# A change to a kernel

A Trainium2 kernel in raw Bass. Each change is traced through the code before it is run; then its result is given, and at the end why.

## The inputs

From the reference program:

~~~python
D_MODEL = 1024
BATCH = 1
SEQ = 256
DEPTH = 2
N_MIXERS = 2
DIFF_HEAD_DIM = 64
DIFF_HEADS = D_MODEL // (2 * DIFF_HEAD_DIM)
MOBA_HEAD_DIM = 64
MOBA_HEADS = D_MODEL // MOBA_HEAD_DIM
MOBA_BLOCK = 256
MOBA_TOPK = 3
Q_BLOCK = 128
MOBA_Q_CHUNK = 16
D_FF = 2816
N_EXPERTS = 8
TOP_K_EXPERTS = 2
D_EXPERT = 3584
NORM_EPS = 1e-6
SUBLN_EPS = 1e-5
N_DIFF_LAYERS = (DEPTH + 1) // 2
N_MOBA_LAYERS = DEPTH // 2
kernel_name = 'hybrid_diffattn_moba_moe_trunk'
_drawn_inputs = setup_inputs
def setup_inputs(seed: int = 0) -> dict:
    key = jax.random.key(seed)
    ks = jax.random.split(key, 18)
    D = D_MODEL
    nrm = jax.random.normal
    return {
        'x': nrm(ks[0], (BATCH, SEQ, D), jnp.float32),
        'norm_mix': 1.0 + 0.02 * nrm(ks[1], (DEPTH, D), jnp.float32),
        'norm_ffn': 1.0 + 0.02 * nrm(ks[2], (DEPTH, D), jnp.float32),
        'diff_w_qkv': nrm(ks[3], (N_DIFF_LAYERS, D, 3 * D), jnp.float32) * D ** -0.5,
        'diff_w_o': nrm(ks[4], (N_DIFF_LAYERS, D, D), jnp.float32) * D ** -0.5,
        'diff_lambda': 0.1 * nrm(ks[5], (N_DIFF_LAYERS, 4, DIFF_HEAD_DIM), jnp.float32),
        'diff_subln': 1.0 + 0.02 * nrm(ks[6], (N_DIFF_LAYERS, 2 * DIFF_HEAD_DIM), jnp.float32),
        'moba_w_qkv': nrm(ks[7], (N_MOBA_LAYERS, D, 3 * D), jnp.float32) * D ** -0.5,
        'moba_w_o': nrm(ks[8], (N_MOBA_LAYERS, D, D), jnp.float32) * D ** -0.5,
        'ffn_w_gate': nrm(ks[9], (N_DIFF_LAYERS, D, D_FF), jnp.float32) * D ** -0.5,
        'ffn_w_up': nrm(ks[10], (N_DIFF_LAYERS, D, D_FF), jnp.float32) * D ** -0.5,
        'ffn_w_down': nrm(ks[11], (N_DIFF_LAYERS, D_FF, D), jnp.float32) * D_FF ** -0.5,
        'moe_router': nrm(ks[12], (N_MOBA_LAYERS, D, N_EXPERTS), jnp.float32) * D ** -0.5,
        'moe_w_gate': nrm(ks[13], (N_MOBA_LAYERS, N_EXPERTS, D, D_EXPERT), jnp.float32) * D ** -0.5,
        'moe_w_up': nrm(ks[14], (N_MOBA_LAYERS, N_EXPERTS, D, D_EXPERT), jnp.float32) * D ** -0.5,
        'moe_w_down': nrm(ks[15], (N_MOBA_LAYERS, N_EXPERTS, D_EXPERT, D), jnp.float32) * D_EXPERT ** -0.5,
        'final_norm': 1.0 + 0.02 * nrm(ks[16], (D,), jnp.float32),
    }
def setup_inputs(seed=0):
    import zlib
    import numpy as np
    out = dict(_drawn_inputs(seed))
    spreads = {}
    factors = {}
    for name, (base, spread) in spreads.items():
        noise = np.random.default_rng([zlib.crc32(name.encode()), seed]).standard_normal(out[name].shape)
        drawn = base * np.exp(spread * noise) if base else spread * noise
        out[name] = __import__('jax').numpy.asarray(drawn.astype(out[name].dtype))
    for name, factor in factors.items():
        out[name] = (out[name] * factor).astype(out[name].dtype)
    return out
~~~

## The kernel

This version passes the check below. Parts that the changes do not touch are left out, as marked.

~~~python
import math
from contextlib import ExitStack
import numpy as np
import concourse.bass as bass
from concourse import mybir
F32 = mybir.dt.float32
F32R = mybir.dt.float32r
I32 = mybir.dt.int32
U32 = mybir.dt.uint32
ALU = mybir.AluOpType
ACT = mybir.ActivationFunctionType
AX = mybir.AxisListType
P = 128
GROUP = 512
RING = 7
HL = 6
AHEAD = 5
GS = 8
# ... lines 19 to 22 left out
def trunk(nc, x, norm_mix, norm_ffn, diff_w_qkv, diff_w_o, diff_lambda, diff_subln, moba_w_qkv, moba_w_o,
          ffn_w_gate, ffn_w_up, ffn_w_down, moe_router, moe_w_gate, moe_w_up, moe_w_down, final_norm, out):
    _, T, D = x.shape
    TB = T // P
    KD = D // P
    FF = ffn_w_gate.shape[2]
    E, DE = moe_w_gate.shape[1], moe_w_gate.shape[3]
    W = 512
# ... lines 31 to 33 left out
    PAIRS = D // P
    UNITS = PAIRS * TB
    EPS, SUB_EPS, SUB = 1e-6, 1e-5, 1.0 - (0.8 - 0.6 * math.exp(0.0))
    LAM_INIT = 0.8 - 0.6 * math.exp(0.0)
# ... lines 38 to 41 left out
    slots = []
    def cols(w, k, c, n):
        return w[0].rearrange("(k p) n -> p k n", p=P)[:, :, c:c + n]
    def rows(w, r, n):
        return w[0][r:r + n, :].rearrange("(g p) n -> p g n", p=P)
# ... lines 47 to 53 stand in the diff
            slots.append((rows(wo, r, W), GS))
        if layer == 0:
# ... lines 56 to 58 left out
            for c in range(NF + 1):
# ... lines 60 to 64 left out
                if c > 0:
                    down_slot[c - 1] = len(slots)
                    slots.append((rows(ffn_w_down, (c - 1) * W, width[c - 1]), width[c - 1] // P * D // GROUP))
# ... lines 68 to 73 stand in the diff
    dve_upto = [n - pool_upto[n] for n in range(NG + 1)]
    item_slots = [("gate", 0), ("up", 0)]
# ... lines 76 to 82 left out
    with ExitStack() as ctx:
        def sb(name, shape, dt=F32, stack=ctx):
            return stack.enter_context(nc.sbuf_tensor(name, shape, dt))
        def sem(name):
            return ctx.enter_context(nc.semaphore(name))
        ring = sb("ring", [P, RING, SLOT])
        whi = sb("whi", [P, HL, GROUP], F32R)
        wlo = sb("wlo", [P, HL, GROUP], F32R)
        xhi = sb("xhi", [P, KD, T], F32R)
        xlo = sb("xlo", [P, KD, T], F32R)
        res = sb("res", [P, TB, D])
        rowbuf = sb("rowbuf", [P, TB, D])
        rt = sb("rt", [P, KD, E])
        expert_no = sb("expert_no", [P, E])
        ident = sb("ident", [P, P])
        ones = sb("ones", [P, P])
        before = sb("before", [P, P])
        slotno = sb("slotno", [P, P])
        gain_rows = sb("gain_rows", [40, P])
        gain_cols = sb("gain_cols", [P, 40])
        small = sb("small", [P, 16])
        ssq = sb("ssq", [P, 5, TB])
        rstd = sb("rstd", [P, 5, TB])
        q_scale = sb("q_scale", [P, 2, PAIRS])
# ... lines 107 to 109 left out
        prob_inv = sb("prob_inv", [P, 2, UNITS, 2])
        mix = sb("mix", [P, UNITS])
        head_ssq = sb("head_ssq", [P, TB, PAIRS])
        head_rstd = sb("head_rstd", [P, TB, PAIRS])
        attn = ExitStack()
        qT = sb("qT", [P, PAIRS, T], F32, attn)
        kT = sb("kT", [P, PAIRS, T], F32, attn)
        val = sb("val", [P, TB, D], F32, attn)
        probs = sb("probs", [P, 2, 2, T], F32, attn)
        lam = probs[:, 0, 0, :].rearrange("p (a d) -> p a d", a=4)
        lam_prod = probs[:, 0, 1, 0:64]
        junk = sb("junk", [P, P], F32, attn)
        probsT = sb("probsT", [P, 2, 4, P], F32, attn)
# ... lines 123 to 125 left out
        gain = hid[:, :, :].rearrange("p b n -> p (b n)")
# ... lines 127 to 156 left out
        extra_f = sb("extra_f", [P, 4])
        extra = sb("extra", [P, 4], I32)
        psA = ctx.enter_context(nc.psum_tensor("psA", [P, 2, W], F32))
# ... lines 160 to 166 stand in the diff
        hi_done = sem("hi_done")
        lo_dve = sem("lo_dve")
        lo_pool = sem("lo_pool")
        group_used = sem("group_used")
        consts = sem("consts")
        ones_set = sem("ones_set")
        gains_T = sem("gains_T")
        gains_set = sem("gains_set")
        lam_exp = sem("lam_exp")
        lam_dot = sem("lam_dot")
        ssq_done = sem("ssq_done")
        rstd_done = sem("rstd_done")
        rows_done = sem("rows_done")
        turn_done = sem("turn_done")
        xhi_done = sem("xhi_done")
        xlo_done = sem("xlo_done")
        qkv_done = sem("qkv_done")
        score_done = sem("score_done")
        min_done = sem("min_done")
        exp_done = sem("exp_done")
        mixed = sem("mixed")
        probT_done = sem("probT_done")
        probT_out = sem("probT_out")
        pv_done = sem("pv_done")
        o_done = sem("o_done")
        o_ssq = sem("o_ssq")
# ... lines 193 to 224 left out
        m_hlo = sem("m_hlo")
# ... lines 226 to 231 stand in the diff
            return ring[:, s % RING, g * GROUP:(g + 1) * GROUP]
        def wait_group(eng, n):
            if by_pool[n]:
                eng.wait_ge(lo_pool, pool_upto[n + 1])
            else:
                eng.wait_ge(lo_dve, dve_upto[n + 1])
# ... lines 238 to 246 left out
        def wait_item_group(eng, i, m):
# ... lines 248 to 250 left out
            else:
# ... lines 252 to 262 stand in the diff
                    sp.wait_ge(lo_pool, pool_upto[n])
                dst = ring[:, s % RING, 0:groups * GROUP].rearrange("p (k n) -> p k n", n=src.shape[2])
                sp.dma_start(dst, src).then_inc(slot_full[s % RING], 16)
# ... lines 266 to 275 left out
            def item(e):
                for j, (kind, c) in enumerate(item_slots):
# ... lines 278 to 280 left out
                    else:
                        w = moe_w_gate if kind == "gate" else moe_w_up
                        src = w[0][e, :, c * W:(c + 1) * W].rearrange("(k p) n -> p k n", p=P)
# ... lines 284 to 293 left out
            for tb in range(TB):
                sp.wait_ge(out_rows, tb + 1)
                sp.dma_start(out[0, tb * P:(tb + 1) * P, :], rowbuf[:, tb, :]).then_inc(stored, 16)
# ... lines 297 to 307 stand in the diff
                    s, g = group_of[m]
                    if g == 0:
                        act.wait_ge(slot_full[s % RING], 16 * (s // RING + 1))
                    if m >= HL:
                        act.wait_ge(group_used, m - HL + 1)
                    nc.scalar.copy(whi[:, m % HL, :], ring_group(s, g)).then_inc(hi_done, 1)
                split[0] = max(split[0], min(n, NG))
            def square_sums(norm, arrived):
                for tb in range(TB):
# ... lines 317 to 336 stand in the diff
                keys = (u % TB + 1) * P
                if u >= 2:
# ... lines 339 to 386 stand in the diff
                square_sums(2 * layer + 1, lambda tb: (res_done, 2 * TB * layer + tb + 1))
                if layer == 0:
                    build(2)
                    for c in range(NF):
                        w = width[c]
                        split_to(first_group[gate_slot[c] + 1] + AHEAD)
                        act.wait_ge(group_used, first_group[gate_slot[c] + 1])
                        nc.scalar.activation(hid[:, :, 0:w], psA[:, :, 0:w], ACT.Silu).then_inc(silu_done, 1)
                        last = down_slot[c - 1] if c else up_slot[c]
# ... lines 396 to 450 left out
        def _(pool):
            links = [0]
            def link(ins):
                links[0] += 1
                ins.then_inc(chain_pool, 1)
                pool.wait_ge(chain_pool, links[0])
# ... lines 457 to 476 left out
            def halve_to(n):
                for m in range(halved[0], min(n, NG)):
                    if by_pool[m]:
                        s, g = group_of[m]
                        pool.wait_ge(hi_done, m + 1)
                        nc.gpsimd.tensor_tensor(wlo[:, m % HL, :], ring_group(s, g), f(whi[:, m % HL, :]),
                                                ALU.subtract).then_inc(lo_pool, 1)
                halved[0] = max(halved[0], min(n, NG))
            def root(norm):
                for tb in range(TB):
                    pool.wait_ge(ssq_done, TB * norm + tb + 1)
                    at = rstd[:, norm, tb:tb + 1]
# ... lines 489 to 496 stand in the diff
                nc.gpsimd.tensor_tensor(at, at, halfneg[:, 0:PAIRS], ALU.pow).then_inc(o_rstd, 1)
            halve_to(first_group[first_slot["ffn", 0]] + HL)
# ... lines 499 to 515 left out
        def _(dve):
            links = [0]
            def link(ins):
                links[0] += 1
                ins.then_inc(chain_dve, 1)
                dve.wait_ge(chain_dve, links[0])
            halved = [0]
            def halve_to(n):
                for m in range(halved[0], min(n, NG)):
                    if not by_pool[m]:
                        s, g = group_of[m]
                        dve.wait_ge(hi_done, m + 1)
# ... lines 528 to 557 stand in the diff
                keys = (u % TB + 1) * P
# ... lines 559 to 565 stand in the diff
                ins.then_inc(min_done, 1)
            def combine(u):
                keys = (u % TB + 1) * P
                dve.wait_ge(exp_done, u + 1)
                link(nc.vector.reciprocal(prob_inv[:, 0, u, :], prob_sum[:, 0, u, :]))
                link(nc.vector.tensor_scalar(mix[:, u:u + 1], prob_sum[:, 0, u, 0:1], prob_inv[:, 0, u, 1:2],
                                             small[:, 4:5], ALU.mult, ALU.mult))
# ... lines 573 to 604 stand in the diff
            for layer in range(2):
                for pair in range(PAIRS):
# ... lines 607 to 654 stand in the diff
                for tb, ps in enumerate((psA, psB)):
# ... lines 656 to 662 stand in the diff
                    halve_to(first_group[up_slot[c] + 1] + AHEAD)
                    dve.wait_ge(silu_done, c + 1)
                    dve.wait_ge(group_used, first_group[up_slot[c] + 1])
                    nc.vector.tensor_tensor(hid[:, :, 0:w], psB[:, :, 0:w], hid[:, :, 0:w], ALU.mult).then_inc(hid_done, 1)
                    last = down_slot[c - 1] if c else up_slot[c]
                    halve_to(first_group[last + 1] + AHEAD)
                    for q in range(w // (2 * P)):
                        dve.wait_ge(hhi_done, 2 * c + q + 1)
                        nc.vector.tensor_tensor(
                            hlo[:, 2 * q:2 * q + 2, :].rearrange("p k t -> p (k t)"), psB[:, q, :],
                            f(hhi[:, 2 * q:2 * q + 2, :]).rearrange("p k t -> p (k t)"), ALU.subtract).then_inc(hlo_done, 1)
                end = first_group[first_slot["qkv", 1]]
                halve_to(end + HL)
# ... lines 676 to 689 stand in the diff
            for tb in range(TB):
# ... lines 691 to 693 left out
            nc.vector.tensor_tensor(wtmp[:, 1, :], top[:, :, 1], top[:, :, 0], ALU.subtract).then_inc(wdiff, 1)
# ... lines 695 to 812 left out
            for tb in range(TB):
                dve.wait_ge(rstd_done, TB * 4 + tb + 1)
                nc.vector.scalar_tensor_tensor(out=rowbuf[:, tb, :], in0=res[:, tb, :], scalar=rstd[:, 4, tb:tb + 1],
                                               in1=gain, op0=ALU.mult, op1=ALU.mult).then_inc(out_rows, 1)
        @block.tensor
        def _(pe):
            mm = nc.tensor.matmul
            def three(ps, xh, xl, wh, wl, start, stop, shared=False):
# ... lines 821 to 829 stand in the diff
                        pe.wait_ge(rows_done, ROWS_BEFORE[b] + q // 2 + 1)
                    for tb in range(TB):
# ... lines 832 to 885 stand in the diff
                n, tb = UNITS * layer + u, u % TB
                if layer == 0:
# ... lines 888 to 948 stand in the diff
                for c in range(NF + 1):
# ... lines 950 to 1072 left out
~~~

## The check

Each version is built for the chip and then run in the instruction-level simulator with its race detector on. The run must end, and the outputs must be finite and agree with the reference within bounds. A version can fail by a data race, a semaphore race, a deadlock, NaN or inf, wrong values, a read of memory that it has not written, or a refusal by the build. The simulator fills memory that was never written with NaN and refuses most reads of bytes that still belong to an earlier tile.

## Change 1, to the kernel above

~~~diff
--- before.py
+++ after.py
@@ -47,7 +47,7 @@
     first_slot = {}
     for layer, (wqkv, wo) in enumerate(((diff_w_qkv, diff_w_o), (moba_w_qkv, moba_w_o))):
         first_slot["qkv", layer] = len(slots)
-        for c in (0, D, W, D + W, 2 * D, 2 * D + W):
+        for c in (0, D, 2 * D, W, D + W, 2 * D + W):
             slots.append((cols(wqkv, KD, c, W), GS))
         first_slot["wo", layer] = len(slots)
         for r in (0, W):
@@ -68,6 +68,15 @@
     NS = len(slots)
     first_group = [sum(g for _, g in slots[:s]) for s in range(NS + 1)]
     NG = first_group[NS]
+    STEPS = UNITS + 2
+    FILL = ([4, 4, 3, 3, 3, 3, 3, 2, 3, 3, 1, 0, 1, 1, 1, 1, 1, 0], [4, 4, 3, 3, 3, 3, 3, 2, 3, 3, 1, 0, 1, 1, 1, 1, 1, 1])
+    HALF_BUILD = 11
+    filled = [[first_group[first_slot["qkv", layer] + 2] + sum(FILL[layer][:t]) for t in range(STEPS + 1)]
+              for layer in range(2)]
+    ends = [[[s for s in range(first_slot["qkv", layer] + 2, first_slot["wo", layer])
+              if filled[layer][t] < first_group[s + 1] <= filled[layer][t + 1]] for t in range(STEPS)]
+            for layer in range(2)]
+    assert all(filled[layer][11] == first_group[first_slot["wo", layer]] for layer in range(2))
     group_of = [(s, g) for s in range(NS) for g in range(slots[s][1])]
     by_pool = [g % POOL_EVERY == POOL_EVERY - 1 for _, g in group_of]
     pool_upto = [sum(by_pool[:n]) for n in range(NG + 1)]
@@ -160,7 +169,8 @@
         psB = ctx.enter_context(nc.psum_tensor("psB", [P, 2, W], F32))
         psY = ctx.enter_context(nc.psum_tensor("psY", [P, 4, W], F32))
         x_in = sem("x_in")
-        small_in = sem("small_in")
+        gains_in = sem("gains_in")
+        lam_in = sem("lam_in")
         gain_in = sem("gain_in")
         router_in = sem("router_in")
         slot_full = [sem(f"slot_full{r}") for r in range(RING)]
@@ -226,6 +236,9 @@
         out_rows = sem("out_rows")
         stored = sem("stored")
         block = ctx.enter_context(nc.Block())
+        def repeat(ap, dim, n):
+            layout = [list(d) for d in ap.ap]
+            return bass.AP(ap.tensor, ap.offset, layout[:dim] + [[0, n]] + layout[dim:])
         def f(ap):
             return ap.bitcast(F32)
         def ring_group(s, g):
@@ -252,11 +265,23 @@
                 eng.wait_ge(lo_dve, i * (IG - IG // POOL_EVERY) + (dve_upto[NG] + m - pool_m + 1))
         BUILDS = [("norm", 0), ("attn", 0), ("norm", 1), ("norm", 2), ("attn", 1), ("norm", 3)]
         ROWS_BEFORE = [0, 2, 4, 6, None, 8]
+        GAIN_ROW = (0, 2 * KD, KD, 3 * KD)
         ROWS_GAINED = 11
+        def turned(b, q):
+            if BUILDS[b][0] == "norm":
+                return psY[:, q, :]
+            return psA[:, q, :] if q < 2 else psY[:, q - 2, :]
         @block.sync
         def _(sp):
-            sp.dma_start(res[:, :, :], x[0].rearrange("(b p) d -> p b d", p=P)).then_inc(x_in, 16)
+            for tb in range(TB):
+                sp.dma_start(res[:, tb, :], x[0, tb * P:(tb + 1) * P, :]).then_inc(x_in, 16)
+            sp.dma_start(gain_rows[0:2 * KD, :], norm_mix.rearrange("l (k p) -> (l k) p", p=P)).then_inc(gains_in, 16)
+            sp.dma_start(gain_rows[2 * KD:4 * KD, :], norm_ffn.rearrange("l (k p) -> (l k) p", p=P)).then_inc(gains_in, 16)
+            sp.dma_start(gain_rows[4 * KD:4 * KD + 1, :], diff_subln[:, :]).then_inc(gains_in, 16)
             for s, (src, groups) in enumerate(slots):
+                if s == 2:
+                    sp.dma_start(lam, diff_lambda[0].partition_broadcast(P)).then_inc(lam_in, 16)
+                    sp.dma_start(rt[:, :, :], moe_router[0].rearrange("(k p) e -> p k e", p=P)).then_inc(router_in, 16)
                 if s >= RING:
                     n = first_group[s - RING + 1]
                     sp.wait_ge(lo_dve, dve_upto[n])
@@ -297,11 +322,6 @@
             sp.wait_ge(stored, 16 * TB)
         @block.scalar
         def _(act):
-            for row, src in ((0, norm_mix[0]), (KD, norm_ffn[0]), (2 * KD, norm_mix[1]), (3 * KD, norm_ffn[1])):
-                act.dma_start(gain_rows[row:row + KD, :], src.rearrange("(k p) -> k p", p=P)).then_inc(small_in, 16)
-            act.dma_start(gain_rows[4 * KD:4 * KD + 1, :], diff_subln[:, :]).then_inc(small_in, 16)
-            act.dma_start(lam, diff_lambda[0].partition_broadcast(P)).then_inc(small_in, 16)
-            act.dma_start(rt[:, :, :], moe_router[0].rearrange("(k p) e -> p k e", p=P)).then_inc(router_in, 16)
             split = [0]
             def split_to(n):
                 for m in range(split[0], min(n, NG)):
@@ -317,20 +337,21 @@
                     act.wait_ge(*arrived(tb))
                     nc.scalar.activation(rowbuf[:, tb, :], res[:, tb, :], ACT.Square,
                                          accum_out=ssq[:, norm, tb:tb + 1]).then_inc(ssq_done, 1)
-            def build(b):
+            def build(b, first=0, last=KD // 2):
                 kind, j = BUILDS[b]
-                for q in range(KD // 2):
+                for q in range(first, last):
+                    bank = turned(b, q)
                     act.wait_ge(turn_done, 4 * b + q + 1)
                     if kind == "norm":
                         for k in range(2 * q, 2 * q + 2):
-                            col = (0, KD, 2 * KD, 3 * KD)[j] + k
-                            ins = nc.scalar.activation(xhi[:, k, :], psY[:, q, (k % 2) * T:(k % 2 + 1) * T], ACT.Copy,
+                            col = GAIN_ROW[j] + k
+                            ins = nc.scalar.activation(xhi[:, k, :], bank[:, (k % 2) * T:(k % 2 + 1) * T], ACT.Copy,
                                                        scale=gain_cols[:, col:col + 1])
                     elif j == 0:
-                        ins = nc.scalar.activation(xhi[:, 2 * q:2 * q + 2, :], psY[:, q, :], ACT.Copy,
+                        ins = nc.scalar.activation(xhi[:, 2 * q:2 * q + 2, :], bank, ACT.Copy,
                                                    scale=gain_cols[:, 4 * KD:4 * KD + 1])
                     else:
-                        ins = nc.scalar.copy(xhi[:, 2 * q:2 * q + 2, :], psY[:, q, :])
+                        ins = nc.scalar.copy(xhi[:, 2 * q:2 * q + 2, :], bank)
                     ins.then_inc(xhi_done, 1)
             def exps(layer, u):
                 n = UNITS * layer + u
@@ -339,48 +360,58 @@
                     act.wait_ge(probT_done, n - 1)
                 act.wait_ge(min_done, n + 1)
                 for i in range(2):
-                    ins = nc.scalar.activation(probs[:, u % 2, i, 0:keys], psY[:, 2 * (u % 2) + i, 0:keys], ACT.Exp,
+                    ins = nc.scalar.activation(probs[:, u % 2, i, 0:keys], psY[:, u % 2, i * T:i * T + keys], ACT.Exp,
                                                scale=-1.0, bias=score_min[:, layer, u, i:i + 1],
                                                accum_out=prob_sum[:, layer, u, i:i + 1])
                 ins.then_inc(exp_done, 1)
-            def copy_probT(u):
-                blocks = u % TB + 1
-                act.wait_ge(probT_done, u + 1)
+            def copy_probT(layer, u):
+                n = UNITS * layer + u
+                blocks = (u % TB + 1) * (1 if layer == 0 else 2)
+                act.wait_ge(probT_done, n + 1)
                 if u >= 2:
-                    act.wait_ge(pv_done, u - 1)
-                nc.scalar.copy(probsT[:, u % 2, 0:blocks, :], psA[:, u % 2, 0:blocks * P]).then_inc(probT_out, 1)
+                    act.wait_ge(pv_done, n - 1)
+                nc.scalar.copy(probsT[:, u % 2, 0:blocks, :], psY[:, 2, 0:blocks * P]).then_inc(probT_out, 1)
+            def copy_out(layer, j):
+                half, kind = divmod(j, 3)
+                act.wait_ge(group_used, first_group[first_slot["qkv", layer] + j + 1])
+                ps = psA if j % 2 == 0 else psB
+                if kind == 0:
+                    for b in range(4):
+                        pair = 4 * half + b
+                        ins = nc.scalar.activation(qT[:, pair, :], ps[:, b // 2, (b % 2) * T:(b % 2 + 1) * T],
+                                                   ACT.Copy, scale=q_scale[:, layer, pair:pair + 1])
+                elif kind == 1:
+                    ins = nc.scalar.copy(kT[:, 4 * half:4 * half + 4, :], ps[:, :, :])
+                else:
+                    ins = nc.scalar.copy(val[:, :, half * W:(half + 1) * W], ps[:, :, :])
+                ins.then_inc(qkv_done, 1)
+            square_sums(0, lambda tb: (x_in, 16 * (tb + 1)))
             split_to(HL)
-            square_sums(0, lambda tb: (x_in, 16))
-            act.wait_ge(lam_dot, 1)
-            nc.scalar.activation(small[:, 2:4], small[:, 0:2], ACT.Exp).then_inc(lam_exp, 1)
             act.wait_ge(gains_set, 1)
             for layer in range(2):
                 if layer == 1:
                     square_sums(2, lambda tb: (res_done, TB + tb + 1))
                 build(3 * layer)
                 s0 = first_slot["qkv", layer]
-                for j in range(6):
+                for j in range(2):
                     split_to(first_group[s0 + j + 1] + AHEAD)
-                    act.wait_ge(group_used, first_group[s0 + j + 1])
-                    ps = psA if j % 2 == 0 else psB
-                    if j in (0, 2):
-                        for b in range(4):
-                            pair = 2 * j + b
-                            ins = nc.scalar.activation(qT[:, pair, :], ps[:, b // 2, (b % 2) * T:(b % 2 + 1) * T],
-                                                       ACT.Copy, scale=q_scale[:, layer, pair:pair + 1])
-                    elif j in (1, 3):
-                        ins = nc.scalar.copy(kT[:, 2 * j - 2:2 * j + 2, :], ps[:, :, :])
-                    else:
-                        ins = nc.scalar.copy(val[:, :, (j - 4) * W:(j - 3) * W], ps[:, :, :])
-                    ins.then_inc(qkv_done, 1)
-                split_to(first_group[first_slot["wo", layer]] + HL)
-                for u in range(UNITS):
-                    exps(layer, u)
-                    if layer == 0 and u >= 1:
-                        copy_probT(u - 1)
+                    copy_out(layer, j)
                 if layer == 0:
-                    copy_probT(UNITS - 1)
-                build(3 * layer + 1)
+                    act.wait_ge(lam_dot, 1)
+                    nc.scalar.activation(small[:, 2:4], small[:, 0:2], ACT.Exp).then_inc(lam_exp, 1)
+                for t in range(STEPS):
+                    if t < UNITS:
+                        exps(layer, t)
+                    split_to(filled[layer][t] + AHEAD + FILL[layer][t] // 2)
+                    if 1 <= t <= UNITS:
+                        copy_probT(layer, t - 1)
+                    split_to(filled[layer][t + 1] + AHEAD)
+                    for s in ends[layer][t]:
+                        copy_out(layer, s - s0)
+                    if t == HALF_BUILD:
+                        build(3 * layer + 1, 0, 2)
+                split_to(first_group[first_slot["wo", layer] + 1] + AHEAD)
+                build(3 * layer + 1, 2, 4)
                 if layer == 1:
                     act.dma_start(gain, norm_ffn[1].partition_broadcast(P)).then_inc(gain_in, 16)
                 split_to(first_group[first_slot["wo", layer] + 2] + HL)
@@ -489,8 +520,11 @@
                     link(nc.gpsimd.tensor_scalar(at, ssq[:, norm, tb:tb + 1], 1.0 / D, EPS, ALU.mult, ALU.add))
                     nc.gpsimd.tensor_tensor(at, at, halfneg[:, 0:1], ALU.pow).then_inc(rstd_done, 1)
             root(0)
-            halve_to(first_group[first_slot["wo", 0]] + HL)
             for half in range(2):
+                if half == 0:
+                    halve_to(filled[0][UNITS // 2 + 2] + AHEAD)
+                else:
+                    halve_to(first_group[first_slot["wo", 0] + 1] + AHEAD)
                 pool.wait_ge(o_ssq, (half + 1) * UNITS // 2)
                 at = head_rstd[:, half, :]
                 link(nc.gpsimd.tensor_scalar(at, head_ssq[:, half, :], 1.0 / P, SUB_EPS, ALU.mult, ALU.add))
@@ -528,30 +562,31 @@
                         nc.vector.tensor_tensor(wlo[:, m % HL, :], ring_group(s, g), f(whi[:, m % HL, :]),
                                                 ALU.subtract).then_inc(lo_dve, 1)
                 halved[0] = max(halved[0], min(n, NG))
-            def norm_rows(norm):
+            def norm_diag(norm):
                 for tb in range(TB):
                     dve.wait_ge(rstd_done, TB * norm + tb + 1)
-                    nc.vector.tensor_scalar(rowbuf[:, tb, :], res[:, tb, :], rstd[:, norm, tb:tb + 1], None,
+                    nc.vector.tensor_scalar(rowbuf[:, tb, 0:P], ident[:, :], rstd[:, norm, tb:tb + 1], None,
                                             ALU.mult).then_inc(rows_done, 1)
-            def build(b):
+            def build(b, first=0, last=KD // 2):
                 kind, j = BUILDS[b]
-                for q in range(KD // 2):
+                for q in range(first, last):
+                    bank = turned(b, q)
                     dve.wait_ge(xhi_done, 4 * b + q + 1)
                     if kind == "norm":
                         for k in range(2 * q, 2 * q + 2):
-                            col = (0, KD, 2 * KD, 3 * KD)[j] + k
+                            col = GAIN_ROW[j] + k
                             ins = nc.vector.scalar_tensor_tensor(
-                                out=xlo[:, k, :], in0=psY[:, q, (k % 2) * T:(k % 2 + 1) * T],
+                                out=xlo[:, k, :], in0=bank[:, (k % 2) * T:(k % 2 + 1) * T],
                                 scalar=gain_cols[:, col:col + 1], in1=f(xhi[:, k, :]), op0=ALU.mult, op1=ALU.subtract)
                     else:
                         hi = f(xhi[:, 2 * q:2 * q + 2, :]).rearrange("p k t -> p (k t)")
                         lo = xlo[:, 2 * q:2 * q + 2, :].rearrange("p k t -> p (k t)")
                         if j == 0:
                             ins = nc.vector.scalar_tensor_tensor(
-                                out=lo, in0=psY[:, q, :], scalar=gain_cols[:, 4 * KD:4 * KD + 1], in1=hi,
+                                out=lo, in0=bank, scalar=gain_cols[:, 4 * KD:4 * KD + 1], in1=hi,
                                 op0=ALU.mult, op1=ALU.subtract)
                         else:
-                            ins = nc.vector.tensor_tensor(lo, psY[:, q, :], hi, ALU.subtract)
+                            ins = nc.vector.tensor_tensor(lo, bank, hi, ALU.subtract)
                     ins.then_inc(xlo_done, 1)
             def minima(layer, u):
                 n = UNITS * layer + u
@@ -559,7 +594,7 @@
                 d = dist[:, 0:P] if u % TB == 0 else dist[:, P:3 * P]
                 dve.wait_ge(score_done, n + 1)
                 for i in range(2):
-                    s = psY[:, 2 * (u % 2) + i, 0:keys]
+                    s = psY[:, u % 2, i * T:i * T + keys]
                     ins = nc.vector.tensor_tensor_reduce(
                         out=s, in0=s, in1=d, scale=slopes[layer][2 * (u // TB) + i], scalar=3e38, op0=ALU.add,
                         op1=ALU.min, accum_out=score_min[:, layer, u, i:i + 1])
@@ -573,32 +608,26 @@
                 nc.vector.scalar_tensor_tensor(
                     out=probs[:, u % 2, 0, 0:keys], in0=probs[:, u % 2, 1, 0:keys], scalar=mix[:, u:u + 1],
                     in1=probs[:, u % 2, 0, 0:keys], op0=ALU.mult, op1=ALU.add).then_inc(mixed, 1)
-            def invert_and_copy(u):
-                blocks = 2 * (u % TB + 1)
+            def invert(u):
                 dve.wait_ge(exp_done, UNITS + u + 1)
                 nc.vector.reciprocal(prob_inv[:, 1, u, :], prob_sum[:, 1, u, :]).then_inc(mixed, 1)
-                dve.wait_ge(probT_done, UNITS + u + 1)
-                if u >= 2:
-                    dve.wait_ge(pv_done, UNITS + u - 1)
-                nc.vector.tensor_copy(probsT[:, u % 2, 0:blocks, :],
-                                      psA[:, u % 2, 0:blocks * P]).then_inc(probT_out, 1)
             def output_rows(layer, u):
                 pair, tb = u // TB, u % TB
                 dve.wait_ge(pv_done, UNITS * layer + u + 1)
                 rows_ = rowbuf[:, tb, pair * P:(pair + 1) * P]
                 if layer == 0:
-                    nc.vector.tensor_scalar(rows_, psB[:, u % 2, 0:P], prob_inv[:, 0, u, 0:1], None,
+                    nc.vector.tensor_scalar(rows_, psY[:, 3, 0:P], prob_inv[:, 0, u, 0:1], None,
                                             ALU.mult).then_inc(o_done, 1)
                     dve.wait_ge(o_done, u + 1)
+                    at = tb * (PAIRS // 2) + pair % (PAIRS // 2)
                     nc.vector.tensor_tensor_reduce(
                         out=junk[:, :], in0=rows_, in1=rows_, scale=1.0, scalar=0.0, op0=ALU.mult, op1=ALU.add,
-                        accum_out=head_ssq[:, u // (UNITS // 2), u % (UNITS // 2):u % (UNITS // 2) + 1]).then_inc(o_ssq, 1)
+                        accum_out=head_ssq[:, pair // (PAIRS // 2), at:at + 1]).then_inc(o_ssq, 1)
                 else:
                     dve.wait_ge(mixed, UNITS + u + 1)
-                    for i in range(2):
-                        ins = nc.vector.tensor_scalar(rows_[:, 64 * i:64 * i + 64], psB[:, u % 2, 64 * i:64 * i + 64],
-                                                      prob_inv[:, 1, u, i:i + 1], None, ALU.mult)
-                    ins.then_inc(o_done, 1)
+                    nc.vector.tensor_tensor(rows_.rearrange("p (i d) -> p i d", i=2),
+                                            psY[:, 3, 0:P].rearrange("p (i d) -> p i d", i=2),
+                                            repeat(prob_inv[:, 1, u, :], 2, 64), ALU.mult).then_inc(o_done, 1)
             def add_to_residual(tb, ps):
                 r = res[:, tb, :]
                 return nc.vector.tensor_tensor(r, ps.rearrange("p b n -> p (b n)"), r, ALU.add)
@@ -607,48 +636,54 @@
                     for i in range(2):
                         nc.vector.memset(q_scale[64 * i:64 * i + 64, layer, pair:pair + 1],
                                          -SCALE / slopes[layer][2 * pair + i])
-            dve.wait_ge(small_in, 16 * 6)
-            for i in range(2):
-                ins = nc.vector.tensor_tensor_reduce(
-                    out=lam_prod, in0=lam[:, 2 * i, :], in1=lam[:, 2 * i + 1, :], scale=1.0, scalar=0.0,
-                    op0=ALU.mult, op1=ALU.add, accum_out=small[:, i:i + 1])
-                if i == 0:
-                    link(ins)
-            ins.then_inc(lam_dot, 1)
             halve_to(HL)
+            dve.wait_ge(consts, 1)
+            norm_diag(0)
             dve.wait_ge(gains_T, 1)
             nc.vector.tensor_copy(gain_cols[:, 0:4 * KD], psA[:, 0, 0:4 * KD])
             nc.vector.tensor_scalar(gain_cols[:, 4 * KD:4 * KD + 1], psA[:, 0, 4 * KD:4 * KD + 1], SUB, None,
                                     ALU.mult).then_inc(gains_set, 1)
-            norm_rows(0)
-            dve.wait_ge(lam_exp, 1)
-            link(nc.vector.tensor_tensor(small[:, 5:6], small[:, 3:4], small[:, 2:3], ALU.subtract))
-            link(nc.vector.tensor_scalar(small[:, 4:5], small[:, 5:6], -LAM_INIT, None, ALU.add))
             for layer in range(2):
                 build(3 * layer)
-                halve_to(first_group[first_slot["wo", layer]] + HL)
+                halve_to(filled[layer][0] + AHEAD)
                 if layer == 0:
-                    dve.wait_ge(consts, 1)
-                for u in range(UNITS + 2):
-                    if u < UNITS:
-                        minima(layer, u)
-                    if 1 <= u <= UNITS:
+                    dve.wait_ge(lam_in, 16)
+                    for i in range(2):
+                        ins = nc.vector.tensor_tensor_reduce(
+                            out=lam_prod, in0=lam[:, 2 * i, :], in1=lam[:, 2 * i + 1, :], scale=1.0, scalar=0.0,
+                            op0=ALU.mult, op1=ALU.add, accum_out=small[:, i:i + 1])
+                        if i == 0:
+                            link(ins)
+                    ins.then_inc(lam_dot, 1)
+                    dve.wait_ge(lam_exp, 1)
+                    link(nc.vector.tensor_tensor(small[:, 5:6], small[:, 3:4], small[:, 2:3], ALU.subtract))
+                    link(nc.vector.tensor_scalar(small[:, 4:5], small[:, 5:6], -LAM_INIT, None, ALU.add))
+                for t in range(STEPS):
+                    if t < UNITS:
+                        minima(layer, t)
+                    if 1 <= t <= UNITS:
                         if layer == 0:
-                            combine(u - 1)
+                            combine(t - 1)
                         else:
-                            invert_and_copy(u - 1)
-                    if u >= 2:
-                        output_rows(layer, u - 2)
-                    if layer == 0 and u in (UNITS // 2 + 1, UNITS + 1):
-                        half = 0 if u < UNITS else 1
+                            invert(t - 1)
+                    halve_to(filled[layer][t] + AHEAD + FILL[layer][t] // 2)
+                    if t >= 2:
+                        output_rows(layer, t - 2)
+                    halve_to(filled[layer][t + 1] + AHEAD)
+                    if layer == 0 and t in (UNITS // 2 + 2, STEPS - 1):
+                        half = 0 if t < UNITS else 1
+                        if half:
+                            halve_to(first_group[first_slot["wo", 0] + 1] + AHEAD)
                         dve.wait_ge(o_rstd, half + 1)
-                        for m in range(half * UNITS // 2, (half + 1) * UNITS // 2):
-                            pair, tb = m // TB, m % TB
-                            rows_ = rowbuf[:, tb, pair * P:(pair + 1) * P]
-                            ins = nc.vector.tensor_scalar(
-                                rows_, rows_, head_rstd[:, half, m % (UNITS // 2):m % (UNITS // 2) + 1], None, ALU.mult)
+                        for tb in range(TB):
+                            rows_ = rowbuf[:, tb, half * W:(half + 1) * W].rearrange("p (h d) -> p h d", d=P)
+                            factor = head_rstd[:, half, tb * (PAIRS // 2):(tb + 1) * (PAIRS // 2)]
+                            ins = nc.vector.tensor_tensor(rows_, rows_, repeat(factor, 2, P), ALU.mult)
                         ins.then_inc(rows_done, 1)
-                build(3 * layer + 1)
+                    if t == HALF_BUILD:
+                        build(3 * layer + 1, 0, 2)
+                halve_to(first_group[first_slot["wo", layer] + 1] + AHEAD)
+                build(3 * layer + 1, 2, 4)
                 end = first_group[first_slot["wo", layer] + 2]
                 halve_to(end + HL)
                 dve.wait_ge(group_used, end)
@@ -656,7 +691,7 @@
                     add_to_residual(tb, ps[:, :, :]).then_inc(res_done, 1)
                 if layer == 1:
                     break
-                norm_rows(1)
+                norm_diag(1)
                 build(2)
                 for c in range(NF):
                     w = width[c]
@@ -676,14 +711,16 @@
                 dve.wait_ge(group_used, end)
                 for tb in range(TB):
                     add_to_residual(tb, psY[:, 2 * tb:2 * tb + 2, :]).then_inc(res_done, 1)
-                norm_rows(2)
+                norm_diag(2)
             dve.wait_ge(rt_split, 1)
             nc.vector.tensor_tensor(rt_lo[:, :, :], rt[:, :, :], f(rt_hi[:, :, :]), ALU.subtract).then_inc(rt_split, 1)
-            norm_rows(3)
+            norm_diag(3)
             build(5)
             dve.wait_ge(gain_in, 16)
+            dve.wait_ge(turn_done, 4 * 6)
             for tb in range(TB):
-                ins = nc.vector.tensor_tensor(rowbuf[:, tb, :], rowbuf[:, tb, :], gain, ALU.mult)
+                ins = nc.vector.scalar_tensor_tensor(out=rowbuf[:, tb, :], in0=res[:, tb, :], scalar=rstd[:, 3, tb:tb + 1],
+                                                     in1=gain, op0=ALU.mult, op1=ALU.mult)
             ins.then_inc(rows_done, 1)
             dve.wait_ge(logit_mm, 1)
             link(nc.vector.tensor_copy(logit[:, :, :], psA[:, 0, 0:TB * E].rearrange("p (b e) -> p b e", e=E)))
@@ -821,9 +858,9 @@
                 mm(ps, xh, wh, start=start, stop=False, skip_group_check=shared)
                 mm(ps, xh, wl, start=False, stop=False, skip_group_check=shared)
                 return mm(ps, xl, wh, start=False, stop=stop, skip_group_check=shared)
-            def build(b):
+            def build(b, first=0, last=KD // 2):
                 kind, j = BUILDS[b]
-                for q in range(KD // 2):
+                for q in range(first, last):
                     if b == 4:
                         pe.wait_ge(o_done, UNITS + (q // 2 + 1) * UNITS // 2)
                     elif kind == "attn":
@@ -832,54 +869,82 @@
                         if kind == "norm" and q == 0:
                             pe.wait_ge(rows_done, ROWS_BEFORE[b] + tb + 1)
                         for k in range(2):
-                            ins = nc.tensor.transpose(psY[:, q, k * T + tb * P:k * T + (tb + 1) * P],
-                                                      rowbuf[:, tb, (2 * q + k) * P:(2 * q + k + 1) * P], ident[:, :])
+                            at = turned(b, q)[:, k * T + tb * P:k * T + (tb + 1) * P]
+                            chunk = slice((2 * q + k) * P, (2 * q + k + 1) * P)
+                            if kind == "norm":
+                                ins = mm(at, res[:, tb, chunk], rowbuf[:, tb, 0:P], start=True, stop=True)
+                            else:
+                                ins = nc.tensor.transpose(at, rowbuf[:, tb, chunk], ident[:, :])
                     ins.then_inc(turn_done, 1)
+            def cols_group(s, g, b, ps, w=W):
+                n, per = first_group[s] + g, GROUP // w
+                wait_group(pe, n)
+                for kk in range(per):
+                    k = per * g + kk
+                    pe.wait_ge(xlo_done, 4 * b + k // 2 + 1)
+                    for tb in range(TB):
+                        xs = slice(tb * P, (tb + 1) * P)
+                        ws = slice(kk * w, (kk + 1) * w)
+                        ins = three(ps[:, tb, 0:w], xhi[:, k, xs], xlo[:, k, xs], whi[:, n % HL, ws],
+                                    wlo[:, n % HL, ws], k == 0, k == KD - 1)
+                ins.then_inc(group_used, 1)
             def cols_slot(s, b, ps, w=W):
-                per = GROUP // w
                 for g in range(slots[s][1]):
-                    n = first_group[s] + g
-                    wait_group(pe, n)
-                    for kk in range(per):
-                        k = per * g + kk
-                        if k % 2 == 0:
-                            pe.wait_ge(xlo_done, 4 * b + k // 2 + 1)
-                        for tb in range(TB):
-                            xs = slice(tb * P, (tb + 1) * P)
-                            ws = slice(kk * w, (kk + 1) * w)
-                            ins = three(ps[:, tb, 0:w], xhi[:, k, xs], xlo[:, k, xs], whi[:, n % HL, ws],
-                                        wlo[:, n % HL, ws], k == 0, k == KD - 1)
-                    ins.then_inc(group_used, 1)
-            def turned_slot(s, b, ps):
-                for k in range(KD):
-                    n = first_group[s] + k
-                    wait_group(pe, n)
-                    pe.wait_ge(xlo_done, 4 * b + k // 2 + 1)
-                    for fb in range(4):
-                        ws = slice(fb * P, (fb + 1) * P)
-                        ins = three(ps[:, fb // 2, (fb % 2) * T:(fb % 2 + 1) * T], whi[:, n % HL, ws],
-                                    wlo[:, n % HL, ws], xhi[:, k, :], xlo[:, k, :],
-                                    k == 0 and fb % 2 == 0, k == KD - 1, shared=True)
-                    ins.then_inc(group_used, 1)
+                    cols_group(s, g, b, ps, w)
+            def turned_group(s, k, b, ps):
+                n = first_group[s] + k
+                wait_group(pe, n)
+                pe.wait_ge(xlo_done, 4 * b + k // 2 + 1)
+                for fb in range(4):
+                    ws = slice(fb * P, (fb + 1) * P)
+                    ins = three(ps[:, fb // 2, (fb % 2) * T:(fb % 2 + 1) * T], whi[:, n % HL, ws],
+                                wlo[:, n % HL, ws], xhi[:, k, :], xlo[:, k, :],
+                                k == 0 and fb % 2 == 0, k == KD - 1, shared=True)
+                ins.then_inc(group_used, 1)
+            def qkv_group(layer, j, g):
+                if g == 0:
+                    if j >= 2:
+                        pe.wait_ge(qkv_done, 6 * layer + j - 1)
+                    elif layer == 0:
+                        pe.wait_ge(gains_set, 1)
+                (cols_group if j % 3 == 2 else turned_group)(first_slot["qkv", layer] + j, g, 3 * layer,
+                                                             psA if j % 2 == 0 else psB)
+            def rows_group(s, g, left, outs, first, last):
+                n, (k, half) = first_group[s] + g, divmod(g, 2)
+                wait_group(pe, n)
+                xh, xl = left(k)
+                for tb in range(TB):
+                    xs = slice(tb * P, (tb + 1) * P)
+                    ins = three(outs[tb][:, half, :], xh[:, xs], xl[:, xs], whi[:, n % HL, :],
+                                wlo[:, n % HL, :], first and k == 0, last and g >= slots[s][1] - 2)
+                ins.then_inc(group_used, 1)
             def rows_slot(s, left, outs, first, last):
                 for g in range(slots[s][1]):
-                    n, (k, half) = first_group[s] + g, divmod(g, 2)
-                    wait_group(pe, n)
-                    xh, xl = left(k)
-                    for tb in range(TB):
-                        xs = slice(tb * P, (tb + 1) * P)
-                        ins = three(outs[tb][:, half, :], xh[:, xs], xl[:, xs], whi[:, n % HL, :],
-                                    wlo[:, n % HL, :], first and k == 0, last and g >= slots[s][1] - 2)
-                    ins.then_inc(group_used, 1)
+                    rows_group(s, g, left, outs, first, last)
+            def wo_group(layer, j, g):
+                def attn_left(k):
+                    if j == 0 and g == 0:
+                        pe.wait_ge(xlo_done, 4 * (3 * layer + 1) + 2)
+                    elif j == 1:
+                        pe.wait_ge(xlo_done, 4 * (3 * layer + 1) + 2 + k // 2 + 1)
+                    return xhi[:, 4 * j + k, :], xlo[:, 4 * j + k, :]
+                rows_group(first_slot["wo", layer] + j, g, attn_left, (psA, psB), j == 0, j == 1)
+            def fill(layer, first, last):
+                for n in range(first, last):
+                    s, g = group_of[n]
+                    if s < first_slot["wo", layer]:
+                        qkv_group(layer, s - first_slot["qkv", layer], g)
+                    else:
+                        wo_group(layer, s - first_slot["wo", layer], g)
             def scores(layer, u):
                 n, pair, tb = UNITS * layer + u, u // TB, u % TB
                 keys = (tb + 1) * P
-                pe.wait_ge(qkv_done, 6 * layer + (2 if pair < 4 else 4))
+                pe.wait_ge(qkv_done, 6 * layer + (2 if pair < PAIRS // 2 else 5))
                 if u >= 2:
                     pe.wait_ge(exp_done, n - 1)
                 for i in range(2):
                     rows_ = slice(64 * i, 64 * i + 64)
-                    ins = mm(psY[:, 2 * (u % 2) + i, 0:keys], qT[rows_, pair, tb * P:(tb + 1) * P],
+                    ins = mm(psY[:, u % 2, i * T:i * T + keys], qT[rows_, pair, tb * P:(tb + 1) * P],
                              kT[rows_, pair, 0:keys], start=True, stop=True)
                 ins.then_inc(score_done, 1)
             def turn_probs(layer, u):
@@ -888,61 +953,55 @@
                     pe.wait_ge(mixed, u + 1)
                 else:
                     pe.wait_ge(exp_done, n + 1)
-                if u >= 2:
-                    pe.wait_ge(probT_out, n - 1)
-                else:
-                    pe.wait_ge(qkv_done, 6 * layer + 5)
+                if u >= 1:
+                    pe.wait_ge(probT_out, n)
                 at = 0
                 for i in range(1 if layer == 0 else 2):
                     for kb in range(tb + 1):
-                        ins = nc.tensor.transpose(psA[:, u % 2, at * P:(at + 1) * P],
+                        ins = nc.tensor.transpose(psY[:, 2, at * P:(at + 1) * P],
                                                   probs[:, u % 2, i, kb * P:(kb + 1) * P], ident[:, :])
                         at += 1
                 ins.then_inc(probT_done, 1)
             def weigh_values(layer, u):
                 n, pair, tb = UNITS * layer + u, u // TB, u % TB
                 pe.wait_ge(probT_out, n + 1)
-                if u >= 2:
-                    pe.wait_ge(o_done, n - 1)
-                else:
-                    pe.wait_ge(qkv_done, 6 * layer + 6)
+                pe.wait_ge(qkv_done, 6 * layer + (3 if pair < PAIRS // 2 else 6))
+                if u >= 1:
+                    pe.wait_ge(o_done, n)
                 heads = 1 if layer == 0 else 2
                 wide = P // heads
                 for i in range(heads):
                     for kb in range(tb + 1):
                         c = pair * P + i * wide
-                        ins = mm(psB[:, u % 2, i * wide:(i + 1) * wide], probsT[:, u % 2, i * (tb + 1) + kb, :],
+                        ins = mm(psY[:, 3, i * wide:(i + 1) * wide], probsT[:, u % 2, i * (tb + 1) + kb, :],
                                  val[:, kb, c:c + wide], start=kb == 0, stop=kb == tb)
                 ins.then_inc(pv_done, 1)
             pe.wait_ge(consts, 1)
-            pe.wait_ge(small_in, 16 * 6)
+            pe.wait_ge(gains_in, 16 * 3)
             nc.tensor.transpose(psA[:, 0, 0:4 * KD + 1], gain_rows[0:4 * KD + 1, :],
                                 ident[0:4 * KD + 1, 0:4 * KD + 1]).then_inc(gains_T, 1)
             for layer in range(2):
                 b = 3 * layer
                 build(b)
-                s0 = first_slot["qkv", layer]
-                for j in range(6):
-                    if j >= 2:
-                        pe.wait_ge(qkv_done, 6 * layer + j - 1)
-                    elif layer == 0:
-                        pe.wait_ge(gains_set, 1)
-                    (turned_slot if j < 4 else cols_slot)(s0 + j, b, psA if j % 2 == 0 else psB)
-                for u in range(UNITS + 2):
-                    if u < UNITS:
-                        scores(layer, u)
-                    if 1 <= u <= UNITS:
-                        turn_probs(layer, u - 1)
-                    if u >= 2:
-                        weigh_values(layer, u - 2)
-                build(b + 1)
-                pe.wait_ge(o_done, UNITS * (layer + 1))
                 for j in range(2):
-                    def attn_left(g, j=j):
-                        k = 4 * j + g
-                        pe.wait_ge(xlo_done, 4 * (b + 1) + k // 2 + 1)
-                        return xhi[:, k, :], xlo[:, k, :]
-                    rows_slot(first_slot["wo", layer] + j, attn_left, (psA, psB), j == 0, j == 1)
+                    for g in range(GS):
+                        qkv_group(layer, j, g)
+                for t in range(STEPS):
+                    start, stop = filled[layer][t], filled[layer][t + 1]
+                    middle = start + FILL[layer][t] // 2
+                    if t < UNITS:
+                        scores(layer, t)
+                    fill(layer, start, middle)
+                    if 1 <= t <= UNITS:
+                        turn_probs(layer, t - 1)
+                    fill(layer, middle, stop)
+                    if t >= 2:
+                        weigh_values(layer, t - 2)
+                    if t == HALF_BUILD:
+                        build(b + 1, 0, 2)
+                fill(layer, filled[layer][STEPS], first_group[first_slot["wo", layer] + 1])
+                build(b + 1, 2, 4)
+                fill(layer, first_group[first_slot["wo", layer] + 1], first_group[first_slot["wo", layer] + 2])
                 if layer == 1:
                     break
                 build(2)
~~~

### Trace

1. Hunks in order.
- Slot order becomes q0,k0,v0,q1,k1,v1.
- `FILL`, `filled` and `ends` spread qkv and wo groups over 18 attention steps.
- `small_in` becomes `gains_in` and `lam_in`.
- `repeat` builds a step-0 access pattern; `turned` picks psA or psY banks.
- x is loaded by two DMAs on `x_in`; the small loads move to sync.
- Scalar: `build` takes ranges, scores move to psY bank `u % 2`, probT to psY bank 2, and copy-outs are interleaved.
- Pool: halving bounds change.
- Vector: `norm_diag`, `invert`, fused row scaling, interleaved halving, and a final `rowbuf` rewrite.
- Tensor: norm build is a matmul of res by a diagonal; fills run between score, transpose and value steps; outputs go to psY bank 3.

2. Counts. UNITS=16, STEPS=18. `filled[0]` from group 16 is 16,20,24,27,30,33,36,39,41,44,47,48,48,49,50,51,52,53,53. The index 11 value is 48, the wo start, so the assert holds. Layer 1 prefixes agree up to 11 and end at 6 wo groups. `ends` puts slot 2 at t=1 (24), slot 3 at t=4 (32), slot 4 at t=7 (40) and slot 5 at t=10 (48).

3. Do the fills deadlock? The hi split of group m waits `group_used` m-5. At t=10, `split_to(53)` needs 47, which tensor reached at t=9. Tensor then fills 47, whose hi and lo are covered by the earlier bound of 52. Pool stops at `filled[0][10]+5` = 52 and waits `o_ssq` 8, which comes from `output_rows(7)` at t=9. Vector waits `o_rstd` 1 at t=10 after its halving to 53. No cycle. At t=17, half 1 halves to 61; group 60 needs `group_used` 55, and tensor fills 53..55 before `build(b+1, 2, 4)`. These groups need only `xlo_done` +2. This closes.

4. Do qkv results arrive in time? Unit 8 scores at t=8 wait `qkv_done` 5, and slot 4 is copied at t=7. `weigh_values(8)` at t=10 waits 6; tensor has filled group 47 before it, and scalar copies slot 5 after `copy_probT(9)`, whose transpose tensor issued earlier. Slot 4 starts at t=4 and needs `qkv_done` 3 from t=1; slot 5 starts at t=7 and needs 4 from t=4. Fine.

5. Does the half build clash? At t=11 it writes psA banks 0 and 1. Slot 4's psA copy is covered by `qkv_done` 6, already waited. xhi chunks 0..3 were last read by group 47, before the turning instruction. The layer 0 rows need `rows_done` 3, produced at t=10; layer 1 waits `o_done` 24, meaning units 0..7. Wo group 0 waits `xlo_done` +2 before overwriting psA. The later half uses psY banks 0 and 1 after `rows_done` 4 or `o_done` 32, so the scores have been read.

6. Bank 2 and bank 3 reuse: `pe.wait_ge(probT_out, n)` and `pe.wait_ge(o_done, n)` now cover every earlier unit, so one bank each suffices. probsT still alternates, guarded by `pv_done` n-1.

7. lam lives in probs. Vector reads it after `lam_in` 16 and before `minima(0,0)`, and `exps(0,0)` waits `min_done` 1. Scalar waits `lam_dot` after `copy_out(0,1)`, while vector's bound is 21, which scalar split at j=1. Closed. `gains_in` is waited at 48, the full total of three DMAs. Gain rows are norm_mix 0..15 and norm_ffn 16..31, so `GAIN_ROW = (0, 2*KD, KD, 3*KD)` matches the norms.

8. Norm build: `mm(at, res[:, tb, chunk], rowbuf[:, tb, 0:P])` computes res.T @ diag(rstd), the scaled transpose. res is [128,128], and the diagonal is written after the rstd wait. ident is ready by the `consts` wait. The final rewrite of rowbuf waits `turn_done` 24, which is 4 × 6 builds, so values agree.

9. `head_ssq` column is `tb*4 + pair%4` and the factor slice is `tb*4:(tb+1)*4`; both cover [half, 8]. `repeat` gives [P,4,128] and [P,2,64] as inputs only. Legal.

10. The x load now reads `for tb in range(TB): sp.dma_start(res[:, tb, :], ...).then_inc(x_in, 16)`, two DMAs with no wait between. Scalar does `square_sums(0, lambda tb: (x_in, 16 * (tb + 1)))`, so tb=0 waits for 16 while 32 are in flight. Does 16 mean the first half landed? The Trainium skill (DMA: Bandwidth & Descriptors) says each DMA's increments arrive one per engine, engines finish independently, and two in-flight DMAs sharing one semaphore can fill the count early. With 15 from the first and 1 from the second, the wait passes while 8 partitions of `res[:, 0, :]` are still being written. Nothing else guards the Square read. Before, one DMA made the 16 unambiguous. This is a wait that different increments can meet.

11. Score banks. The two matmuls use rows 0..63 and 64..127, hence different row tiles, and now write the same bank `psY[:, u % 2, i*T...]`; earlier they used banks `2*(u%2)+i`. The Trainium skill's PSUM page says two TensorE writes from different row tiles of one tiling mode into one bank × quadrant raise a collision, and no wait stands between i=0 and i=1. This is a second fault on the chip; whether the simulator flags it is not shown by the code.

12. Weighing. Deadlock and wrong-value suspicions closed. Two remain: the partial wait on `x_in`, met by the first Square, and the row-tile bank sharing, met much later at the first scores. The first is a property of the semaphore use on every schedule and comes first, so the forecast is a semaphore race on `x_in`, with a bank conflict as the alternative.

Verdict before the run: it fails with a semaphore race (chance of passing: 17 in 100).

### Result

The version failed with a semaphore race.

~~~text
SemaphoreRace: Activation (I-521) waits for semaphore $100 x_in >= 16, which can be met by SP (I-52) (incremented it to 16) and also by SP (I-53) (incremented it to 32): on hardware the wait may pass after either.
~~~

## Trying a fix

Step 10 of the trace found this fault: the two `res` loads are SP's I-52 and I-53, both on `x_in`, and Activation's I-521 is the first Square's wait for 16. The repair gives each load its own count. One semaphore per half keeps the early start that waiting for 32 would lose.

~~~diff
--- before.py
+++ after.py
@@ -169,5 +169,5 @@
         psB = ctx.enter_context(nc.psum_tensor("psB", [P, 2, W], F32))
         psY = ctx.enter_context(nc.psum_tensor("psY", [P, 4, W], F32))
-        x_in = sem("x_in")
+        x_in = [sem(f"x_in{tb}") for tb in range(TB)]
         gains_in = sem("gains_in")
         lam_in = sem("lam_in")
@@ -275,5 +275,5 @@
         def _(sp):
             for tb in range(TB):
-                sp.dma_start(res[:, tb, :], x[0, tb * P:(tb + 1) * P, :]).then_inc(x_in, 16)
+                sp.dma_start(res[:, tb, :], x[0, tb * P:(tb + 1) * P, :]).then_inc(x_in[tb], 16)
             sp.dma_start(gain_rows[0:2 * KD, :], norm_mix.rearrange("l (k p) -> (l k) p", p=P)).then_inc(gains_in, 16)
             sp.dma_start(gain_rows[2 * KD:4 * KD, :], norm_ffn.rearrange("l (k p) -> (l k) p", p=P)).then_inc(gains_in, 16)
@@ -386,5 +386,5 @@
                     ins = nc.scalar.copy(val[:, :, half * W:(half + 1) * W], ps[:, :, :])
                 ins.then_inc(qkv_done, 1)
-            square_sums(0, lambda tb: (x_in, 16 * (tb + 1)))
+            square_sums(0, lambda tb: (x_in[tb], 16))
             split_to(HL)
             act.wait_ge(gains_set, 1)
~~~

Each `x_in[tb]` receives only one increment of 16, so a wait for 16 means that half of `res` has landed. `gains_in` is waited at its full 48 and needs nothing. The patch adds one semaphore, and a left-out line that names `x_in` would break. The larger risk is a second fault hidden so far: the two score matmuls of different row tiles now share `psY[:, u % 2]`, which the check may or may not flag. Chance of passing: 70 in 100.

The patched version failed with a data race.

~~~text
PsumBankConflict: PSUM bank conflict (core 0): PE WRITE(psY) and the earlier PE WRITE(psY) both use PSUM bank 4, partitions 0-31, and nothing orders them: the earlier instruction is PE instruction #210 and engine PE is only synchronized with PE instructions through #209. PSUM collision: two Tensor Engine matmuls from different row tiles (stationary operands at SBUF partitions 0 and 64, tiling mode 64x128) write the same PSUM bank quadrant (partitions 0-127 and 0-127) without ordering. The PE array runs different row tiles of one tiling mode concurrently; on trn2 this is NRT error 1004 (PSUM_COLLISION) at 4 or more fp32 columns per matmul and silently wrong sums at 1-2 columns. Order the two with a semaphore wait, or put them on different banks. (neuron-cc's scheduler fences such pairs, in a pass concourse does not run; Tile serializes the accesses to each PSUM bank.)
[cut]
~~~

### A second try, on top of the first

The `x_in` race is gone; the fault it hid, found in step 11, now shows. PE writes bank 4 twice, unordered. `psA` and `psB` hold two banks each, so bank 4 is `psY[:, 0]`, the score bank of the even units. Change 1 moved both heads from banks `2 * (u % 2) + i` to `u % 2`, and in `scores` head 0 reads SBUF partitions from 0 and head 1 from 64: two row tiles. Other columns do not help, because a collision goes by bank and quadrant. A bank per head would let PE write unit u+1 where unit u is still read, and the other banks are taken by the fills, `probsT` and values. So head 1 must wait for head 0's completion. The value products use all 128 rows. The message's tail is cut.

~~~diff
--- before.py
+++ after.py
@@ -193,4 +193,5 @@
         qkv_done = sem("qkv_done")
         score_done = sem("score_done")
+        score_half = sem("score_half")
         min_done = sem("min_done")
         exp_done = sem("exp_done")
@@ -947,4 +948,7 @@
                     ins = mm(psY[:, u % 2, i * T:i * T + keys], qT[rows_, pair, tb * P:(tb + 1) * P],
                              kT[rows_, pair, 0:keys], start=True, stop=True)
+                    if i == 0:
+                        ins.then_inc(score_half, 1)
+                        pe.wait_ge(score_half, n + 1)
                 ins.then_inc(score_done, 1)
             def turn_probs(layer, u):
~~~

Head 0's matmul raises `score_half` once per unit, and n counts units over both layers, so the wait for n + 1 means exactly this matmul. PE waits only on its own earlier instruction, so no cycle arises. `score_done` still rises once per unit and `minima` is untouched. Head 1's start clears only bits, and head 0 is already complete. A third fault in the fills or the half build could still show, though the trace's counts there hold. Chance of passing: 75 in 100.

The patched version passed the check.

The pass confirms both repairs in the simulator; the patched version was not run on a chip. The patch cures both faults: each x load has its own count, and head 1's score matmul starts after head 0's has completed. What it gives up is the overlap of the two heads' score matmuls. The split load, the interleaved fills and the two score banks all stay. No hunk was tested alone. One name in the second try is loose: `probsT` is an SBUF tensor, and the PSUM bank meant there, `psY[:, 2]`, takes the transposes that are copied into it.

## Why change 1 failed

A count shared by two DMAs in flight does not identify either one below the full total, because their engines finish independently (the Trainium skill's DMA page). The kernel before the change had one DMA on `x_in`, so 16 could only mean the whole of `res`. On a chip the Square could read rows that have not landed and give a wrong sum.

Queue order does not separate them, and neither do disjoint columns. Before the change, the index `2 * (u % 2) + i` gave each head its own bank. On a chip two such writes at once are a collision error, or silently wrong sums for very narrow outputs; the scores here are at least 128 columns wide.

The trace in hindsight. The forecast was right, and its alternative was a real fault too. Step 10 decided the first failure. Step 11 had the second, and left open whether the simulator flags it; the run of the first try shows that it does, once the race on `x_in` no longer comes first.

Step 5 is false in one place: "xhi chunks 0..3 were last read by group 47". Slot 5 holds groups 40 to 47 with one k each, so chunks 0..3 are last read by groups 40..43, and group 47 reads chunk 7. The ordering it argued for still holds.

To carry over. When one DMA is split into several on the same semaphore, check each wait below the full total: an increment that it does not count must be ordered after the wait, or after the increments that it counts.
